# A change to a kernel

A Trainium2 kernel in raw Bass. Each change is traced through the code before it is run; then its result is given, and at the end why.

## The inputs

From the reference program:

~~~python
D_MODEL = 1024
BATCH = 1
SEQ = 256
DEPTH = 1
CHUNK = 64
D_POOL = D_MODEL // 2
POOL_WINDOWS = (2, 4, 8, 16)
POOL_GROUPS = len(POOL_WINDOWS)
POOL_GROUP_DIM = D_POOL // POOL_GROUPS
D_CONV = D_MODEL // 2
CONV_WIDTH = 3
D_IN = D_POOL + 3 * D_CONV + 2 * D_MODEL
N_KEYS = 128
N_EXPERTS = N_KEYS * N_KEYS
PEER_HEADS = 8
PEER_QUERY_DIM = 256
PEER_HALF = PEER_QUERY_DIM // 2
PEER_TOPK = 16
PEER_TOKEN_BLOCK = 128
RMS_EPS = 1e-6
A_HEADS = 8
A_HEAD_DIM = 128
IDX_HEADS = 8
IDX_DIM = 64
TOPK_MAX = 256
Q_BLOCK = 128
REL_BUCKETS = 32
REL_MAX_DIST = 128
B_HEADS = 8
B_HEAD_DIM = D_MODEL // B_HEADS
B_CHUNK = 64
C_HEADS = 4
C_QK_DIM = 256
C_V_DIM = 512
C_CHUNK = 128
N_GROUPS = 4
EXPERTS_PER_GROUP = 8
N_EXPERTS_2 = N_GROUPS * EXPERTS_PER_GROUP
EXPERT_TOPK = 2
D_EXPERT = 512
EPS = 1e-6
A_WIDTH = A_HEADS * A_HEAD_DIM
B_WIDTH = B_HEADS * B_HEAD_DIM
C_QK_WIDTH = C_HEADS * C_QK_DIM
C_V_WIDTH = C_HEADS * C_V_DIM
N_IN = sum(IN_SPLITS)
_drawn_inputs = setup_inputs
def setup_inputs(seed=0):
    out = dict(first_inputs(seed))
    for name, value in second_inputs(seed + 1).items():
        if name != "x":
            out[name + "_2"] = value
    return out
def setup_inputs(seed=0):
    import zlib
    import numpy as np
    out = dict(_drawn_inputs(seed))
    spreads = {}
    factors = {'pool_scale': 2.871,
     'rel_bias_2': 2.79,
     'norm2_g_2': 3.129,
     'hgrn_norm_g_2': 8.0,
     'router_group_b_2': 8.0,
     'router_expert_b_2': 8.0}
    for name, (base, spread) in spreads.items():
        noise = np.random.default_rng([zlib.crc32(name.encode()), seed]).standard_normal(out[name].shape)
        drawn = base * np.exp(spread * noise) if base else spread * noise
        out[name] = jnp.asarray(drawn.astype(out[name].dtype))
    for name, factor in factors.items():
        out[name] = (out[name] * factor).astype(out[name].dtype)
    return out
~~~

## The kernel

This version passes the check below. Parts that the changes do not touch are left out, as marked.

~~~python
from contextlib import ExitStack
import numpy as np
import concourse.bass as bass
from concourse import mybir
F32 = mybir.dt.float32
F32R = mybir.dt.float32r
U32 = mybir.dt.uint32
I32 = mybir.dt.int32
ALU = mybir.AluOpType
ACT = mybir.ActivationFunctionType
AX = mybir.AxisListType
# ... lines 12 to 18 stand in the diff
ATT_SCALE = float(128) ** -0.5
C_ID, C_IOTA = 0, 128
# ... lines 21 to 23 left out
class Queue:
# ... lines 25 to 27 left out
    def wait(self, *tokens):
        for t in tokens:
# ... lines 30 to 35 left out
            if self.met.get(sem.name, 0) < value:
                self.met[sem.name] = value
                self.ops.append(lambda e, s=sem, v=value: e.wait_ge(s, v))
    def last(self):
        return (self.sem, self.count) if self.count else None
    def do(self, fn, *tokens):
        if self.linked:
            self.wait(self.last())
        self.wait(*tokens)
        self.count += 1
        self.ops.append(lambda e: fn(e).then_inc(self.sem, 1))
        return (self.sem, self.count)
    def plain(self, fn, *tokens):
        self.wait(*tokens)
        self.ops.append(fn)
    def dma(self, group, fn, *tokens):
        self.wait(*tokens)
        group.count += 16
        self.ops.append(lambda e: fn(e).then_inc(group.sem, 16))
        return (group.sem, group.count)
# ... lines 56 to 58 left out
class Chunk:
    def __init__(self, n, src, cols, sems):
        self.n, self.src, self.cols, self.slot = n, src, cols, n % RING
        self.tok = (sems[n % RING], 16 * (n // RING + 1))
        self.done = None
class Bank:
    def __init__(self, ap):
        self.ap, self.free = ap, None
class Part:
    def __init__(self, chunk, view, last, eng):
        self.chunk, self.view, self.last, self.eng = chunk, view, last, eng
class Splitter:
    def __init__(self, T, A, chunk, bufs):
        self.T, self.A, self.chunk, self.bufs = T, A, chunk, bufs
        self.free = [None] * len(bufs)
        self.parts, self.taken, self.made = [], 0, 0
    def expect(self, src, engines, cut):
        c = self.chunk(src)
        c.done = []
        for q in range(4):
            if cut == "cols":
                v = c.ap.rearrange("p (k n) -> p k n", k=8)[:, :, q * 128:q * 128 + 128]
            else:
                v = c.ap[:, q * 1024:q * 1024 + 1024]
            self.parts.append(Part(c, v, q == 3, engines[q % len(engines)]))
# ... lines 84 to 97 left out
        p.tok = p.eng.do(lambda e: e.tensor_tensor(lo, p.view, hi.bitcast(F32), ALU.subtract), a, p.chunk.tok,
                         self.free[i])
        p.chunk.done = [a, p.tok] + p.chunk.done[:3]
    def give(self, p, token):
        self.free[self.parts.index(p) % PARTS] = token
def free_dims(ap, *dims):
    return bass.AP(tensor=ap.tensor, offset=ap.offset, ap=[list(ap.ap[0])] + [list(d) for d in dims])
def build(nc, a, out):
    ctx = ExitStack()
    with ctx:
        def sb(name, n, dt=F32):
            return ctx.enter_context(nc.sbuf_tensor(name, [P, n], dt))
        def sem(name):
# ... lines 111 to 117 stand in the diff
        mod_d = nc.dram_tensor("mod_scratch", [6, 1024], F32, kind="Internal").ap()
        rr_d = nc.dram_tensor("rr_scratch", [8, 512], F32, kind="Internal").ap()
        ring_sems = [sem(f"s_ring{i}") for i in range(RING)]
        V = Queue(sem("s_dve"), True)
        A = Queue(sem("s_act"), True)
        G = Queue(sem("s_pool"), True)
        T = Queue(sem("s_pe"), False)
        def group(name):
            return Group(sem("d_" + name))
        chunks = []
        def chunk(src, cols=4096):
            c = Chunk(len(chunks), src, cols, ring_sems)
            chunks.append(c)
            c.ap = ring[c.slot][:, 0:cols]
            return c
        usable = list(range(8))
        turn = [0]
        def bank():
            b = banks[usable[turn[0] % len(usable)]]
            turn[0] += 1
            return b
        scopes = [ExitStack()]
        names = [0]
        def ar(n, dt=F32):
            names[0] += 1
            return scopes[-1].enter_context(nc.sbuf_tensor(f"t{names[0]}", [P, n], dt))[:, :]
        def inner():
            scopes.append(ExitStack())
# ... lines 146 to 154 left out
        def r3(ap, n):
            return ap.rearrange("p (a b) -> p a b", a=n)
        def mm(o, l, r, start, stop):
            return lambda e: e.matmul(o, l, r, start=start, stop=stop)
        x = r3(x_t[:, :], 2)
        ident = cid[:, C_ID:C_ID + 128]
        iota = cid[:, C_IOTA:C_IOTA + 16]
        g_c = group("const")
# ... lines 163 to 168 stand in the diff
        cvw = ar(12)
        A.dma(g_c, lambda e: e.dma_start(pgw, a["pgw"]))
        A.dma(g_c, lambda e: e.dma_start(invc, a["cst"][:, C_INV:C_INV + 1024]))
        A.dma(g_c, lambda e: e.dma_start(pcs, a["pcs"]))
        A.dma(g_c, lambda e: e.dma_start(cvw, a["cvw"]))
        def row_load(q, grp, i, src, *toks):
# ... lines 175 to 192 stand in the diff
            V.do(lambda e: e.reciprocal(r, sq), *toks)
# ... lines 194 to 236 left out
        def proj_t(sp, rhs, evac, *toks):
            xh, xl = rhs
            for half in range(2):
                b = bank()
                for j in range(2):
                    p = sp.take()
                    o = b.ap[:, j * 256:j * 256 + 256]
                    for k in range(8):
                        T.plain(mm(o, p.lo[:, k, :], xh[:, k, :], k == 0, False), p.tok, b.free, *toks)
                    for k in range(8):
                        T.plain(mm(o, p.hi[:, k, :], xl[:, k, :], False, False))
                    for k in range(8):
                        f = mm(o, p.hi[:, k, :], xh[:, k, :], False, k == 7)
                        if k == 7:
                            t = T.do(f)
                        else:
                            T.plain(f)
                    sp.give(p, t)
                    if j == 1:
                        b.free = evac(half, b.ap, t)
                    yield
        def proj_n(sp, lhs, evac, *toks):
            xh, xl = lhs
            bs = [bank(), bank()]
            for q in range(4):
# ... lines 262 to 274 left out
                sp.give(p, ts[1])
                if q == 3:
# ... lines 277 to 285 stand in the diff
                b = bank()
                for k in range(nk):
                    f = mm(b.ap, lhs[:, k, tt * 128:tt * 128 + 128], w[:, k, :], k == 0, k == nk - 1)
                    if k == nk - 1:
                        t = T.do(f)
                    else:
                        T.plain(f, c.tok, b.free, *toks)
                b.free = evac(tt, b.ap, t)
            c.done = t
        hT = (r3(ar(2048, F32R), 8), r3(ar(2048, F32R), 8))
        hN_f = ar(2048)
        hN = r3(hN_f, 2)
# ... lines 298 to 300 left out
        zb, zv, aT, bT = (r3(ar(1024), 4) for _ in range(4))
        pf, cy = r3(pf_f, 4), zv
# ... lines 303 to 327 stand in the diff
            V.do(lambda e, lv=lv, d=d, lo=lo: e.tensor_tensor(
                pp[lv + 1][:, :, lo:272], pp[lv][:, lv > 0:, lo:272], pp[lv][:, lv > 0:, lo - d:272 - d], ALU.add),
# ... lines 330 to 357 left out
        sg = r3(hN_f, 8)
# ... lines 359 to 362 left out
                    def evac(half, ps, t, n=n):
                        k = A.do(lambda e: e.activation(dst[:, 4 * n + 2 * half:4 * n + 2 * half + 2, :], r3(ps, 2),
                                                        ACT.Sigmoid), t, free)
                        got.append(k)
                        return k
                    yield from proj_t(sp, hT, evac, *toks)
            return got, make()
        def branch(c, tmp, kts, blks, sgs, tsg, m0, first, *toks):
# ... lines 371 to 382 left out
            else:
                b.free = V.do(lambda e: e.tensor_tensor(tmp, sgs, r3(b.ap[:, :], 2), ALU.mult), t, tsg)
                k = V.do(lambda e: e.tensor_tensor(m_, m_, tmp, ALU.add))
            return t, k
# ... lines 387 to 393 stand in the diff
                                lambda blk, w=w, rhs=rhs: [(w[:, k, blk * 128:blk * 128 + 128], rhs[:, k, :])
# ... lines 395 to 400 stand in the diff
                return V.do(lambda e: e.tensor_tensor(x[:, tt, n * 512:n * 512 + 512],
                                                      x[:, tt, n * 512:n * 512 + 512], ps, ALU.add), t)
# ... lines 403 to 416 stand in the diff
        topf = ar(512).rearrange("p (t h k) -> p t h k", t=2, h=16)
        cand = ar(2048)
        oh = cand
        junk = cand[:, 0:1024]
        fs = ar(256)
        fp = ar(256).bitcast(U32)
        fa = ar(256).bitcast(U32)
# ... lines 424 to 433 stand in the diff
        hT = (r3(ar(2048, F32R), 8), r3(ar(2048, F32R), 8))
        sp = Splitter(T, A, chunk, split_bufs())
        for n in range(4):
            sp.expect(a["w_q"][n], [G, V], "cols")
# ... lines 438 to 450 stand in the diff
                k = copy_out(half, qT[:, 4 * n + 2 * half:4 * n + 2 * half + 2, :], r3(ps, 2), t)
                t_q.append(k)
                return k
# ... lines 454 to 457 left out
        for tt in range(2):
            for q in range(4):
                b = bank()
                for j in range(4):
# ... lines 462 to 465 left out
                    else:
                        T.plain(f, c.tok, b.free, t_q)
                t_s[tt, q] = b.free = A.do(lambda e, tt=tt, q=q, b=b: e.activation(
# ... lines 469 to 475 stand in the diff
        tops_f, topi_f, topf_f = flat(tops), flat(topi), flat(topf)
        t_idx = {}
        def picks(tt):
# ... lines 479 to 522 left out
            def expo():
                k = A.do(lambda e: e.activation(wts[:, fr], wts[:, fr], ACT.Exp), V.last())
                V.do(lambda e: e.tensor_reduce(sm[:, s0:s0 + 8], w3, AX.X, ALU.add), k)
            steps.append(expo)
# ... lines 527 to 551 stand in the diff
            s = ng[0] % NGB
# ... lines 553 to 557 left out
        def dots(c0):
            for col in range(c0, c0 + 2):
                gather(col)
                s, t = got[col]
                V.do(lambda e, s=s, col=col, hN=hN: e.tensor_tensor_reduce(
                    out=gb[s][:, 0:1024], in0=gb[s][:, 0:1024], in1=hN[:, col // 128, :], scale=1.0, scalar=0.0,
# ... lines 564 to 574 stand in the diff
                 got["act", c0])
            for col in range(c0, c0 + 2):
                s = got[col][0]
# ... lines 578 to 603 stand in the diff
        def run_t(dst, n, toks_out, fn=ACT.Copy):
            def evac(half, ps, t):
                d = dst[:, 4 * n + 2 * half:4 * n + 2 * half + 2, :]
                k = A.do(lambda e: e.activation(d, r3(ps, 2), fn), t)
                toks_out.append(k)
                return k
            return proj_t(sp, hT, evac, ht)
        def run_n(dst, n, toks_out):
            def evac(tt, ps, t):
                d = dst[:, tt, n * 512:n * 512 + 512]
                k = A.do(lambda e: e.activation(d, ps, ACT.Copy), t)
                toks_out.append(k)
                return k
            return proj_n(sp, hT, evac, ht)
        def run_silu(dst, toks_out, free, fix=None):
            def evac(tt, ps, t):
                d = dst[tt]
                k = A.do(lambda e: e.activation(d, ps, ACT.Sigmoid), t, free)
                k = V.do(lambda e: e.tensor_tensor(d, d, ps, ALU.mult), k)
                k2 = V.do(lambda e: e.tensor_tensor(r3(d, 4), r3(d, 4), fix, ALU.mult)) if fix is not None else k
                toks_out.append(k2)
                return k
# ... lines 626 to 637 left out
        GV, GG = [G, V], [G]
        wa, wb, wc = a["w_branch_a_2"], a["w_branch_b_2"], a["w_branch_c_2"]
        raw = wire([("t", w2[4], GV)] + [("t", w2[n], GG) for n in range(4)] + [("n", w2[5], GG), ("n", w2[6], GG)]
                   + [("t", w2[27], GG), ("t", w2[28], GV)] + [("raw", wa[n], "a") for n in range(2)]
                   + [("t", w2[n], GV) for n in (9, 10, 7, 8)] + [("n", w2[n], GV) for n in (11, 12)]
                   + [("n", w2[n], GG) for n in (13, 14)] + [("t", w2[n], GG) for n in (29, 30)]
                   + [("raw", wb[n], "b") for n in range(2)]
                   + [("t", w2[n], GV) for n in range(15, 19)]
# ... lines 646 to 648 left out
        def merge(cks, oT, nk, first, toks, t_sg):
            for n in range(2):
# ... lines 651 to 658 left out
                for c in cs_:
                    c.done = t
# ... lines 661 to 666 stand in the diff
        ikE, ikO = ar(256), ar(256)
# ... lines 668 to 684 left out
        ht = transposes_split(r3(hold, 2), hT[0], hT[1], 8, t_hold)
# ... lines 686 to 689 left out
        b.free = A.do(lambda e, b=b: e.activation(rrs[0:8, :], b.ap[0:8, :], ACT.Copy), t)
# ... lines 691 to 696 left out
        for tt in range(2):
            n = 128 * (tt + 1)
            for h in range(8):
                t_rev = A.dma(g_rev, lambda e, tt=tt, n=n, h=h: e.dma_start(
# ... lines 701 to 706 stand in the diff
        for k in range(8):
# ... lines 708 to 715 left out
        A.do(lambda e, b=b: e.activation(ikE[0:64, :], b.ap[0:64, 0:256], ACT.Copy), t, z1)
        b.free = t_ik = A.do(lambda e, b=b: e.activation(ikO[64:128, :], b.ap[64:128, 0:256], ACT.Copy), t, z2)
        b = bank()
        for tt in range(2):
# ... lines 720 to 729 left out
        b.free = t_iw = V.do(lambda e, b=b: e.tensor_scalar(iw, r3(b.ap[:, 0:16], 2), IDX_SCALE, None, ALU.mult), t)
        for tt in range(2):
# ... lines 732 to 765 left out
        for tt in range(2):
# ... lines 767 to 777 left out
        for tt in range(2):
# ... lines 779 to 802 left out
        for tt in range(2):
# ... lines 804 to 814 left out
        for tt in range(2):
# ... lines 816 to 842 left out
        t_m = merge(raw["a"], oaT, 8, True, t_oa, t_sg)
        toks = barrier()
# ... lines 845 to 851 left out
        masks = ar(8 * 128).bitcast(I32)
# ... lines 853 to 859 stand in the diff
        t_gb = A.dma(g_b, lambda e: e.dma_start(hg, a["hgrn_norm_g_2"][0, :].partition_broadcast(P)))
# ... lines 861 to 863 left out
        G.do(lambda e, E=E: e.memset(E, 1.0))
# ... lines 865 to 875 left out
        V.do(lambda e, bk=bk: e.tensor_tensor(b3(bk), b3(bk), om_b, ALU.mult), t_bf)
        V.do(lambda e, bk=bk: e.tensor_tensor(b3(bk), b3(bk), lb_b, ALU.add))
        t_f = V.do(lambda e, bl=bl, bk=bk: e.tensor_scalar(bl, bk, 2.0 ** -63, None, ALU.max))
        V.do(lambda e, bk=bk: e.tensor_scalar(bk, bk, -1.0, 1.0, ALU.mult, ALU.add))
# ... lines 880 to 947 left out
        V.do(lambda e, E=E, Gt=Gt, bk=bk: e.tensor_tensor(hv(Gt, 0), hv(E, 0), hv(bk, 0), ALU.mult), k, t_mm)
# ... lines 949 to 966 left out
        for tt in range(2):
# ... lines 968 to 982 left out
        V.do(lambda e, sqj=sqj, bq=bq: e.tensor_tensor(sqj, bq, bq, ALU.mult), t_on)
        h_ss, h_ms, h_sq, h_r, h_t = (sst[:, 16 * i:16 * i + 16] for i in range(5))
        V.do(lambda e, sqj=sqj: e.tensor_reduce(h_ss, r3(sqj, 16), AX.X, ALU.add))
        t_e = V.do(lambda e: e.tensor_scalar(h_ms, h_ss, 1.0 / 128, 1e-6, ALU.mult, ALU.add))
        for _ in filler:
# ... lines 988 to 990 left out
        V.do(lambda e, bq=bq: e.tensor_tensor(r3(bq, 16), r3(bq, 16), free_dims(h_r, [1, 16], [0, 128]), ALU.mult))
# ... lines 992 to 994 left out
        t_m = merge(raw["b"], obT, 8, False, t_ob, t_sg)
        toks = barrier()
# ... lines 997 to 1000 left out
        rt1, rt2 = ar(1024), ar(1024)
# ... lines 1002 to 1015 left out
        for src in (cq, ck_):
# ... lines 1017 to 1031 left out
        turned = None
# ... lines 1033 to 1058 left out
        for h in range(4):
# ... lines 1060 to 1083 left out
            t_oc += transposes(oc[i], ocT[:, 4 * h:4 * h + 4, :], 4, k)
            oc_free[i] = T.last()
# ... lines 1086 to 1105 stand in the diff
        lg = ar(72)
        sc4 = ar(96)
        s8 = ar(200)
# ... lines 1109 to 1112 left out
        sel = ar(1024)
        selT = ar(1024)
        xg = (r3(ar(4096, F32R), 8), r3(ar(4096, F32R), 8))
        gsel = ar(32)
        sgb = [ar(512) for _ in range(2)]
        hge = [ar(512) for _ in range(2)]
        hgT = [(r3(ar(512, F32R), 4), r3(ar(512, F32R), 4)) for _ in range(2)]
        bufs = split_bufs()
# ... lines 1121 to 1134 stand in the diff
            for k in range(8):
# ... lines 1136 to 1141 left out
        b.free = V.do(lambda e, b=b: e.tensor_tensor(lg3, r3(b.ap[:, 0:72], 2), free_dims(rbb, [0, 2], [1, 36]), ALU.add), t, t_go)
        gl = lg3[:, :, 0:4]
        vv = lambda o, n: free_dims(sc4[:, o:o + 1], [n, 2], [1, n])
        vb = lambda o, n: free_dims(sc4[:, o:o + 1], [1, 2], [0, n])
        gsum, gp = sc4[:, 2:4], sc4[:, 4:6]
        eqg, ohg = vv(8, 4), vv(16, 4)
        def first_one(dst, src, mx_o, n, tmp_o):
            V.do(lambda e: e.tensor_reduce(sc4[:, mx_o:mx_o + 2], src, AX.X, ALU.max))
            V.do(lambda e: e.tensor_tensor(dst, src, vb(mx_o, n), ALU.is_equal))
            rank = free_dims(iota[:, 0:1], [0, 2], [1, n])
            V.do(lambda e: e.scalar_tensor_tensor(out=dst, in0=rank, scalar=-16.0, in1=dst, op0=ALU.add, op1=ALU.mult))
            V.do(lambda e: e.tensor_reduce(sc4[:, tmp_o:tmp_o + 2], dst, AX.X, ALU.min))
            return V.do(lambda e: e.tensor_tensor(dst, dst, vb(tmp_o, n), ALU.is_equal))
# ... lines 1155 to 1162 left out
        V.do(lambda e, b=b: e.tensor_scalar(pos[:, 0:8], b.ap[:, 0:8], 1.0, None, ALU.add), t)
        V.do(lambda e: e.tensor_tensor(pos[:, 0:8], pos[:, 0:8], sc4[:, 16:24], ALU.mult))
# ... lines 1165 to 1196 stand in the diff
                    t_sel = V.do(lambda e, g=g, tt=tt: e.tensor_scalar(
# ... lines 1198 to 1202 left out
            for k in range(8):
# ... lines 1204 to 1206 left out
                q = A.do(lambda e, k=k, b=b: e.activation(xg[0][:, k, :], b.ap, ACT.Copy), t)
# ... lines 1208 to 1245 stand in the diff
                        for kk in range(2):
                            k, w = 2 * q + kk, slice(kk * 512, kk * 512 + 512)
                            T.plain(mm(b.ap, xg[0][:, k, rows], p.hi[:, w], k == 0, False), p.tok, b.free, t_xg)
                            T.plain(mm(b.ap, xg[1][:, k, rows], p.hi[:, w], False, False))
                            f = mm(b.ap, xg[0][:, k, rows], p.lo[:, w], False, k == 7)
                            if kk:
                                t = T.do(f)
                            else:
# ... lines 1254 to 1266 stand in the diff
                                                         hge[ex % 2][:, j * 128:j * 128 + 128], ident))
                    if j == 3:
                        done["t", ex] = T.do(f)
                    else:
# ... lines 1271 to 1278 stand in the diff
                        yb = y[g % 2][n]
# ... lines 1280 to 1295 left out
            def back(g):
                for tt in range(2):
                    for n in range(2):
# ... lines 1299 to 1318 stand in the diff
            T2, V2, A2 = (Queue(sem(f"s_{n}{p}"), n != "pe") for n in ("pe", "dve", "act"))
            for q in (T2, V2, A2):
                q.wait(*marks)
            sems2 = [sem(f"s_ring{i}_{p}") for i in range(RING)]
            more = []
            def chunk2(src, more=more, sems2=sems2):
                c = Chunk(len(more), src, 4096, sems2)
# ... lines 1326 to 1334 left out
            for q in (T2, V2, A2):
                q.wait(T2.last(), V2.last(), A2.last())
            rest.append((p, T2, V2, A2, more, marks))
# ... lines 1338 to 1344 stand in the diff
        block = ctx.enter_context(nc.Block())
        def run(e, ops):
            for f in ops:
                if isinstance(f, tuple):
                    p, inner = f
# ... lines 1350 to 1354 left out
        def load(e, cs, before):
            for c in cs:
# ... lines 1357 to 1363 left out
                e.dma_start(ring[c.slot][:, 0:c.cols], c.src).then_inc(c.tok[0], 16)
# ... lines 1365 to 1399 left out
    rel = np.maximum(255 - np.arange(512), 0)
# ... lines 1401 to 1419 left out
    def cols(w, cw=512):
# ... lines 1421 to 1427 left out
    aq, ak, av, iq, ik, iw, bq, bf, bi, bg, cq, ck, cv, cg, ga, gb, gc = (
        w2[:, offs[n]:offs[n + 1]] for n in range(17))
# ... lines 1430 to 1467 left out
~~~

## The check

Each version is built for the chip and then run in the instruction-level simulator with its race detector on. The run must end, and the outputs must be finite and agree with the reference within bounds. A version can fail by a data race, a semaphore race, a deadlock, NaN or inf, wrong values, a read of memory that it has not written, or a refusal by the build. The simulator fills memory that was never written with NaN and refuses most reads of bytes that still belong to an earlier tile.

## Change 1, to the kernel above

~~~diff
--- before.py
+++ after.py
@@ -12,7 +12,7 @@
 P = 128
 RING = 3
 PARTS = 4
-NGB = 6
+NGB = 9
 CAP = 128
 BIG = 3.0e38
 IDX_SCALE = float(512) ** -0.5
@@ -111,7 +111,7 @@
             return ctx.enter_context(nc.semaphore(name))
         ring = [sb(f"ring{i}", 4096) for i in range(RING)]
         x_t = sb("x", 2048)
-        grow = [sb(f"g{i}", 1024) for i in range(3)]
+        grow = [sb(f"g{i}", 1024) for i in range(4)]
         cid = sb("cid", 144)
         st = sb("st", 64)
         banks = [Bank(ctx.enter_context(nc.psum_tensor(f"ps{i}", [P, 512], F32))[:, :]) for i in range(8)]
@@ -163,6 +163,8 @@
         A.dma(g_c, lambda e: e.dma_start(x, a["x"].rearrange("b (t p) d -> p (b t) d", p=P)))
         A.dma(g_c, lambda e: e.dma_start(cid[:, :], a["cst"][:, 0:144]))
         inner()
+        hold = ar(2048)
+        inner()
         pgw = ar(512)
         invc = ar(1024)
         pcs = ar(4)
@@ -175,18 +177,23 @@
             return q.dma(grp, lambda e: e.dma_start(grow[i][:, :], src.partition_broadcast(P)), *toks)
         row_load(A, g_c, 0, a["g_mix"][0, :])
         row_load(A, g_c, 1, a["g_ffn"][0, :])
-        c_tok = row_load(A, g_c, 2, a["g_final"])
-        def rmsnorm(src, g, dst, junk, cols, *toks):
-            ss, ms, sq, r, t = (st[:, 2 * i:2 * i + 2] for i in range(5))
-            for tt in range(2):
+        cs, csg, one = ar(8), ar(8), ar(1)
+        adab = ar(512)
+        row_load(A, g_c, 2, a["g_final"])
+        A.dma(g_c, lambda e: e.dma_start(cs, a["c_2"]))
+        c_tok = A.dma(g_c, lambda e: e.dma_start(adab[0:12, :], a["ada_b_2"].rearrange("o (n c) -> (o n) c", n=12)))
+        def rmsnorm(src, g, dst, junk, cols, *toks, tiles=(0, 1)):
+            first, end = tiles[0], tiles[-1] + 1
+            ss, (ms, sq, r, t) = st[:, 0:2], (st[:, 2 * i + first:2 * i + end] for i in range(1, 5))
+            for tt in tiles:
                 s = A.do(lambda e, tt=tt: e.activation(junk, src[:, tt, :], ACT.Square,
                                                        accum_out=ss[:, tt:tt + 1]), *toks)
-            m = V.do(lambda e: e.tensor_scalar(ms, ss, 1.0 / cols, 1e-6, ALU.mult, ALU.add), s)
+            m = V.do(lambda e: e.tensor_scalar(ms, ss[:, first:end], 1.0 / cols, 1e-6, ALU.mult, ALU.add), s)
             s = A.do(lambda e: e.activation(sq, ms, ACT.Sqrt), m)
             inv_sqrt(r, sq, ms, t, s)
-            for tt in range(2):
+            for tt in tiles:
                 k = V.do(lambda e, tt=tt: e.scalar_tensor_tensor(
-                    out=dst[:, tt, :], in0=src[:, tt, :], scalar=r[:, tt:tt + 1], in1=g,
+                    out=dst[:, tt, :], in0=src[:, tt, :], scalar=st[:, 6 + tt:7 + tt], in1=g,
                     op0=ALU.mult, op1=ALU.mult), *toks)
             return k
         def inv_sqrt(r, sq, ms, t, *toks):
@@ -277,9 +284,9 @@
                     for tt in range(2):
                         bs[tt].free = evac(tt, bs[tt].ap, ts[tt])
                 yield
-        def go(gen):
+        def go(gen, beside=lambda: None):
             for _ in gen:
-                pass
+                beside()
         def proj_n32(c, lhs, nk, evac, *toks):
             w = r3(c.ap, nk)
             for tt in range(2):
@@ -303,25 +310,74 @@
         mT = r3(ar(2048), 8)
         tmp = r3(ar(512), 2)
         sp = Splitter(T, A, chunk, split_bufs())
-        for n in range(4):
+        msum = [ar(512) for _ in range(2)]
+        modr = [ar(512) for _ in range(2)]
+        c_ada = []
+        def ada_chunk():
+            c_ada.append(chunk(a["ada_w_2"][len(c_ada)]))
+        for n in range(6):
             sp.expect(a["w_in"][n], [G, V], "cols")
-        sp.expect(a["w_in"][4], [G, V], "cols")
-        sp.expect(a["w_in"][5], [G, V], "cols")
+            ada_chunk()
         c_wbp = chunk(a["wbp"])
-        sp.expect(a["w_in"][6], [G, V], "cols")
-        sp.expect(a["w_in"][7], [G, V], "cols")
+        for n in range(6, 8):
+            sp.expect(a["w_in"][n], [G, V], "cols")
+            ada_chunk()
         c_wbc = chunk(a["wbc"])
-        c_wo = [chunk(a["w_out"][n]) for n in range(2)]
+        ada_chunk()
+        ada_chunk()
+        c_wo = []
+        for n in range(2):
+            c_wo.append(chunk(a["w_out"][n]))
+            ada_chunk()
+        t_ones = G.do(lambda e: e.memset(one, 1.0))
         z1 = G.do(lambda e: e.memset(pp[0][:, :, 0:16], 0.0))
         z2 = G.do(lambda e: e.memset(cu[:, :, 0:2], 0.0))
         ht = transposes_split(hN, hT[0], hT[1], 8, rmsnorm(x, grow[0][:, :], hN, pf_f, 1024, c_tok))
+        k = A.do(lambda e: e.activation(csg, cs, ACT.Sigmoid), c_tok)
+        t_cs = V.do(lambda e: e.tensor_tensor(csg, csg, cs, ALU.mult), k)
+        g_md = [group(f"mod{i}") for i in range(2)]
+        t_om = [None, None]
+        def modulation():
+            t_am = [None, None]
+            ended = []
+            def summed(n, i):
+                b = bank()
+                T.plain(mm(b.ap[0:1, :], one, msum[i], True, False), c_ada[n].done, b.free, t_ones)
+                t_am[i] = T.do(mm(b.ap[0:1, :], ident[0:12, n:n + 1], adab[0:12, :], False, True))
+                return b
+            def stored(n, i, b):
+                b.free = A.do(lambda e: e.activation(modr[i][0:1, :], b.ap[0:1, :], ACT.Copy), t_am[i], t_om[i])
+                t_om[i] = A.dma(g_md[i], lambda e: e.dma_start(
+                    mod_d[n // 2:n // 2 + 1, n % 2 * 512:n % 2 * 512 + 512], modr[i][0:1, :]), b.free)
+            for n, c in enumerate(c_ada):
+                i, w = n % 2, r3(c.ap, 8)
+                V.do(lambda e, i=i, w=w: e.tensor_scalar(msum[i], w[:, 0, :], csg[:, 0:1], None, ALU.mult),
+                     c.tok, t_cs, t_am[i])
+                yield
+                for k in range(1, 8):
+                    c.done = V.do(lambda e, i=i, w=w, k=k: e.scalar_tensor_tensor(
+                        out=msum[i], in0=w[:, k, :], scalar=csg[:, k:k + 1], in1=msum[i], op0=ALU.mult, op1=ALU.add))
+                    if n and k == 3:
+                        ended.append(summed(n - 1, 1 - i))
+                    if n and k == 6:
+                        stored(n - 1, 1 - i, ended.pop())
+                    yield
+            yield
+            yield
+            b = summed(11, 1)
+            yield
+            stored(11, 1, b)
+        ada = modulation()
+        def pour(n=2):
+            for _ in range(n):
+                next(ada, None)
         pre = {}
         for name, dst, off in (("p", pp[0], 16), ("c", cu, 2), ("b", zb, 0), ("v", zv, 0)):
             def evac(half, ps, t, dst=dst, off=off, name=name):
                 k = copy_out(1, dst[:, 2 * half:2 * half + 2, off:off + 256], r3(ps, 2), t)
                 pre.setdefault(name, []).append(k)
                 return k
-            go(proj_t(sp, hT, evac, ht))
+            go(proj_t(sp, hT, evac, ht), pour)
         for lv in range(4):
             d = 1 << lv
             lo = 2 * d - 1
@@ -387,7 +443,7 @@
         t_m = None
         for br, (c, rhs, toks) in enumerate(((c_wbp, aT, t_a), (c_wbc, bT, t_b))):
             t_sg, make = gates(sp, sg, t_m)
-            go(make)
+            go(make, pour)
             w = r3(c.ap, 4)
             for q in range(4):
                 t, t_m = branch(c.tok, tmp,
@@ -395,6 +451,8 @@
                                                            for k in range(4)],
                                 (2 * q, 2 * q + 1), sg[:, 2 * q:2 * q + 2, :], t_sg[q],
                                 2 * q, br == 0, toks)
+                if br:
+                    pour(4)
             c.done = t
         def add_x(tt, n):
             def f(ps, t):
@@ -403,14 +461,18 @@
             return f
         for n in range(2):
             proj_n32(c_wo[n], mT, 8, lambda tt, ps, t, n=n: add_x(tt, n)(ps, t), t_m)
+            pour(8)
+        pour(100)
+        t_md = list(t_om)
         barrier()
         leave()
         inner()
-        hN = r3(ar(2048), 2)
+        hN = r3(hold, 2)
         idx_u = ar(256).bitcast(U32)
         wts = ar(256)
         act = ar(256)
-        S = ar(2 * 16 * 128).rearrange("p (t h k) -> p t h k", t=2, h=16)
+        S_f = ar(2 * 16 * 128)
+        S = S_f.rearrange("p (t h k) -> p t h k", t=2, h=16)
         S2 = ar(256)
         tops = ar(512).rearrange("p (t h k) -> p t h k", t=2, h=16)
         topi = ar(512).bitcast(U32).rearrange("p (t h k) -> p t h k", t=2, h=16)
@@ -424,10 +486,6 @@
         faf = ar(256)
         ab = [ar(256) for _ in range(2)]
         sm = ar(64)
-        cs = ar(8)
-        csg = ar(8)
-        adab = [ar(512) for _ in range(2)]
-        modr = [ar(512) for _ in range(2)]
         qT_f = ar(4096)
         qT = r3(qT_f, 16)
         inner()
@@ -438,13 +496,6 @@
         gbs = [group(f"gb{i}") for i in range(NGB)]
         t_h2 = rmsnorm(x, grow[1][:, :], hN, junk, 1024)
         ht = transposes_split(hN, hT[0], hT[1], 8, t_h2)
-        g_m = group("mod")
-        g_ab = [group(f"adab{i}") for i in range(2)]
-        g_md = [group(f"mod{i}") for i in range(2)]
-        t_cm = A.dma(g_m, lambda e: e.dma_start(cs, a["c_2"]))
-        z = [G.do(lambda e, i=i: e.memset(adab[i], 0.0)) for i in range(2)]
-        k = A.do(lambda e: e.activation(csg, cs, ACT.Sigmoid), t_cm)
-        t_cs = V.do(lambda e: e.tensor_tensor(csg, csg, cs, ALU.mult), k)
         t_q = []
         for n in range(4):
             def evac(half, ps, t, n=n):
@@ -469,7 +520,7 @@
                     S[:, tt, 4 * q:4 * q + 4, :], r3(b.ap[:, :], 4), ACT.Copy), t)
         c.done = t_qT = t
         leave()
-        gb = [qT_f[:, 0:2048], qT_f[:, 2048:4096]] + [ar(2048) for _ in range(NGB - 2)]
+        gb = [qT_f[:, 0:2048], qT_f[:, 2048:4096], S_f[:, 0:2048]] + [ar(2048) for _ in range(NGB - 3)]
         def bc(ap2, off, *dims):
             return free_dims(ap2[:, off:off + 1], *dims)
         flat = lambda ap: ap.rearrange("p t h k -> p (t h k)")
@@ -527,25 +578,24 @@
             v(lambda e: e.reciprocal(sm[:, s0 + 8:s0 + 16], sm[:, s0:s0 + 8]))
             v(lambda e: e.tensor_tensor(w3, w3, free_dims(sm[:, s0 + 8:s0 + 9], [1, 8], [0, 16]), ALU.mult))
             return steps
-        t_am = [None, None]
-        t_om = [None, None]
-        for n in range(12):
-            i = n % 2
-            t_ab = A.dma(g_ab[i], lambda e, n=n, i=i: e.dma_start(adab[i][0:1, :], a["ada_b_2"][:, n * 512:n * 512 + 512]),
-                         t_am[i], z[i])
-            c = chunk(a["ada_w_2"][n])
-            w = r3(c.ap, 8)
-            b = bank()
-            for k in range(8):
-                T.plain(mm(b.ap[0:1, :], csg[:, k:k + 1], w[:, k, :], k == 0, False), c.tok, b.free, t_cs)
-            t_am[i] = c.done = t = T.do(mm(b.ap[0:1, :], ident[:, 0:1], adab[i], False, True), t_ab)
-            b.free = A.do(lambda e, i=i, b=b: e.activation(modr[i][0:1, :], b.ap[0:1, :], ACT.Copy), t, t_om[i])
-            t_om[i] = A.dma(g_md[i], lambda e, n=n, i=i: e.dma_start(
-                mod_d[n // 2:n // 2 + 1, n % 2 * 512:n % 2 * 512 + 512], modr[i][0:1, :]), b.free)
-        t_md = list(t_om)
         for step in picks(0):
             step()
-        gfree = [t_qT] * NGB
+        t_S0 = V.last()
+        g_r = [group(f"row{i}") for i in range(4)]
+        k0 = row_load(A, g_r[0], 0, a["norm1_g_2"][0, :], t_h2)
+        k1 = row_load(A, g_r[1], 1, mod_d[1, :], t_h2, t_md)
+        t_sh = row_load(A, g_r[3], 3, mod_d[0, :], t_md)
+        def scale_rows(s_row, g_row, *toks):
+            return V.do(lambda e: e.scalar_tensor_tensor(
+                out=grow[s_row][:, :], in0=grow[s_row][:, :], scalar=1.0, in1=grow[g_row][:, :],
+                op0=ALU.add, op1=ALU.mult), *toks)
+        scale_rows(1, 0, k0, k1)
+        def finish(tt):
+            rmsnorm(x, grow[2][:, :], x, junk, 1024, V.last(), tiles=(tt,))
+            rmsnorm(x, grow[1][:, :], hN, junk, 1024, V.last(), tiles=(tt,))
+            rows = hN[:, tt, :]
+            return V.do(lambda e: e.tensor_tensor(rows, rows, grow[3][:, :], ALU.add), t_sh)
+        gfree = [t_qT, t_qT, t_S0] + [t_qT] * (NGB - 3)
         ng = [0]
         got = {}
         def gather(col):
@@ -564,11 +614,11 @@
                     op0=ALU.mult, op1=ALU.add, accum_out=act[:, col:col + 1]), t)
             got["act", c0] = A.do(lambda e: e.activation(act[:, c0:c0 + 2], act[:, c0:c0 + 2], ACT.Gelu), V.last())
         later = picks(1)
+        n_later = len(later)
         dots(0)
         for c0 in range(0, 256, 2):
-            for _ in range(3):
-                if later:
-                    later.pop(0)()
+            while later and len(later) > n_later - n_later * (c0 + 2) // 120:
+                later.pop(0)()
             if c0 + 2 < 256:
                 dots(c0 + 2)
             V.do(lambda e, c0=c0: e.tensor_tensor(wts[:, c0:c0 + 2], wts[:, c0:c0 + 2], act[:, c0:c0 + 2], ALU.mult),
@@ -578,26 +628,16 @@
                 gfree[s] = V.do(lambda e, s=s, col=col: e.scalar_tensor_tensor(
                     out=x[:, col // 128, :], in0=gb[s][:, 1024:2048], scalar=wts[:, col:col + 1],
                     in1=x[:, col // 128, :], op0=ALU.mult, op1=ALU.add))
-        t_x = rmsnorm(x, grow[2][:, :], x, junk, 1024, V.last())
-        g_r = [group(f"row{i}") for i in range(3)]
-        def modulated(norm, sc_row, sh_row, dst, junk, *toks):
-            k0 = row_load(A, g_r[0], 0, norm, V.last())
-            k1 = row_load(A, g_r[1], 1, mod_d[sc_row, :], V.last(), t_md)
-            k2 = row_load(A, g_r[2], 2, mod_d[sh_row, :], V.last(), t_md)
-            V.do(lambda e: e.scalar_tensor_tensor(out=grow[1][:, :], in0=grow[1][:, :], scalar=1.0,
-                                                  in1=grow[0][:, :], op0=ALU.add, op1=ALU.mult), k0, k1)
-            rmsnorm(x, grow[1][:, :], dst, junk, 1024, *toks)
-            for tt in range(2):
-                k = V.do(lambda e, tt=tt: e.tensor_tensor(dst[:, tt, :], dst[:, tt, :], grow[2][:, :], ALU.add), k2)
-            return k
+            if c0 == 126:
+                finish(0)
+        t_hold = finish(1)
         w2 = a["w_in_2"]
         barrier()
         leave()
         inner()
         hT = (r3(ar(2048, F32R), 8), r3(ar(2048, F32R), 8))
-        mT_f, hold = ar(2048), ar(2048)
-        mT, sg = r3(mT_f, 8), r3(hold, 8)
-        t_hold = modulated(a["norm1_g_2"][0, :], 1, 0, r3(hold, 2), mT_f[:, 0:1024], t_x)
+        mT = r3(ar(2048), 8)
+        sg = r3(hold, 8)
         rel = ar(512)
         tmp = r3(rel, 2)
         sp = Splitter(T, A, chunk, split_bufs())
@@ -661,6 +701,10 @@
             return k
         inner()
         toks = [T.last(), A.last(), V.last(), G.last()]
+        t_gt1 = row_load(A, g_r[0], 0, mod_d[2, :], toks)
+        k1 = row_load(A, g_r[1], 1, mod_d[4, :], toks)
+        t_sh = row_load(A, g_r[2], 2, mod_d[3, :], toks)
+        k3 = row_load(A, g_r[3], 3, a["norm2_g_2"][0, :], toks)
         aq_f, ak_f = ar(2048), ar(2048)
         aq, ak = r3(aq_f, 8), r3(ak_f, 8)
         iq = r3(ar(1024), 4)
@@ -701,6 +745,8 @@
                     bias[tt][:, h, :], bass.AP(tensor=rr_d.tensor, offset=h * 512 + 128 - tt * 128,
                                                ap=[[1, 128], [1, n]])), t_rr)
         t_aq, t_av, t_iq, t_oa = [], [], [], []
+        t_rows = scale_rows(1, 3, k1, k3)
+        t_gf = row_load(A, g_r[3], 3, a["final_norm_g_2"], t_rows)
         go(run_t(iq, 0, t_iq))
         w3h, w3l = r3(wsh, 8), r3(wsl, 8)
         b = bank()
@@ -853,7 +899,7 @@
         lbt = ar(40)
         hg = ar(128)
         bls = ar(8)
-        sst = ar(96)
+        sst = ar(80)
         g_b = group("hgrn")
         A.dma(g_b, lambda e: e.dma_start(masks, a["masks"]), toks)
         A.dma(g_b, lambda e: e.dma_start(lbt[:, 0:8], a["hgrn_lb_raw_2"]))
@@ -1086,20 +1132,29 @@
         t_sg, make_c = gates(sp, sg, t_m, ht)
         go(make_c)
         t_m = merge(raw["c"], ocT, 16, False, t_oc, t_sg)
-        k0 = row_load(A, g_r[0], 0, mod_d[2, :], V.last())
-        for n in range(2):
-            def evac(tt, ps, t, n=n):
-                k = V.do(lambda e: e.tensor_tensor(rel, ps, grow[0][:, n * 512:n * 512 + 512], ALU.mult), t, k0)
-                V.do(lambda e: e.tensor_tensor(x[:, tt, n * 512:n * 512 + 512], x[:, tt, n * 512:n * 512 + 512],
-                                               rel, ALU.add))
-                return k
-            proj_n32(raw["o"][n], mT, 8, evac, t_m)
+        hN = r3(hold, 2)
+        for tt in range(2):
+            for n in range(2):
+                b = bank()
+                c, w = raw["o"][n], r3(raw["o"][n].ap, 8)
+                for k in range(8):
+                    f = mm(b.ap, mT[:, k, tt * 128:tt * 128 + 128], w[:, k, :], k == 0, k == 7)
+                    if k == 7:
+                        c.done = t = T.do(f)
+                    else:
+                        T.plain(f, c.tok, b.free, t_m)
+                xs = x[:, tt, n * 512:n * 512 + 512]
+                b.free = V.do(lambda e, b=b, n=n: e.tensor_tensor(
+                    rel, b.ap, grow[0][:, n * 512:n * 512 + 512], ALU.mult), t, t_gt1)
+                V.do(lambda e, xs=xs: e.tensor_tensor(xs, xs, rel, ALU.add))
+            rmsnorm(x, grow[1][:, :], hN, rt1, 1024, V.last(), tiles=(tt,))
+            t_hn = V.do(lambda e, tt=tt: e.tensor_tensor(hN[:, tt, :], hN[:, tt, :], grow[2][:, :], ALU.add), t_sh)
+        t_g2 = row_load(A, g_r[0], 0, mod_d[5, :], V.last())
         leave()
         toks = barrier()
         leave()
         inner()
         hT = r3(ar(2048), 8)
-        hN = r3(ar(2048), 2)
         junk = ar(1024)
         rw = ar(8 * 36)
         rbb = ar(36)
@@ -1121,14 +1176,12 @@
         yg = [ar(1024) for _ in range(2)]
         ytmp = ar(512)
         ctx.callback(leave)
+        ctx.callback(leave)
         g_o = group("moe")
         A.dma(g_o, lambda e: e.dma_start(rw, a["rw"]), toks)
         A.dma(g_o, lambda e: e.dma_start(cm, a["cst"][:, C_MOE:C_MOE + 384]))
         t_go = A.dma(g_o, lambda e: e.dma_start(rbb, a["rb"][0, :].partition_broadcast(P)))
-        t_hn = modulated(a["norm2_g_2"][0, :], 4, 3, hN, junk)
         ht = transposes(hN, hT, 8, t_hn)
-        t_g2 = row_load(A, g_r[0], 0, mod_d[5, :], V.last())
-        t_gf = row_load(A, g_r[1], 1, a["final_norm_g_2"], V.last())
         b = bank()
         rw3 = r3(rw, 8)
         for tt in range(2):
@@ -1165,32 +1218,34 @@
         V.do(lambda e: e.tensor_scalar(pos[:, 0:8], pos[:, 0:8], -1.0, None, ALU.add))
         b.free = V.do(lambda e, b=b: e.tensor_reduce(cnt[:, 0:1], b.ap[:, 8:12], AX.X, ALU.max))
         t_many = V.do(lambda e: e.tensor_copy(many, cnt[:, 0:1]))
-        V.do(lambda e: e.tensor_tensor(eqg, gl, vb(0, 4), ALU.subtract))
-        k = A.do(lambda e: e.activation(sc4[:, 8:16], sc4[:, 8:16], ACT.Exp), V.last())
-        V.do(lambda e: e.tensor_reduce(gsum, eqg, AX.X, ALU.add), k)
-        V.do(lambda e: e.reciprocal(gp, gsum))
-        el = free_dims(lg[:, 4:5], [36, 2], [1, 8], [8, 4])
-        prod = s8[:, 0:64]
-        V.do(lambda e: e.tensor_tensor(free_dims(prod, [32, 2], [4, 8], [1, 4]), el,
-                                       free_dims(sc4[:, 16:17], [4, 2], [0, 8], [1, 4]), ALU.mult))
-        ing = r3(s8[:, 64:80], 2)
-        V.do(lambda e: e.tensor_reduce(s8[:, 64:80], free_dims(prod, [4, 16], [1, 4]), AX.X, ALU.add))
-        oh1, oh2, in2 = r3(s8[:, 80:96], 2), r3(s8[:, 96:112], 2), r3(s8[:, 112:128], 2)
-        first_one(oh1, ing, 26, 8, 28)
-        V.do(lambda e: e.scalar_tensor_tensor(out=in2, in0=oh1, scalar=-BIG, in1=ing, op0=ALU.mult, op1=ALU.add))
-        first_one(oh2, in2, 30, 8, 32)
-        gex, den, w1 = sc4[:, 34:36], sc4[:, 36:38], sc4[:, 38:40]
-        k = V.do(lambda e: e.tensor_tensor(gex, sc4[:, 30:32], sc4[:, 26:28], ALU.subtract))
-        k = A.do(lambda e: e.activation(gex, gex, ACT.Exp), k)
-        V.do(lambda e: e.tensor_scalar(den, gex, 1.0, None, ALU.add), k)
-        V.do(lambda e: e.reciprocal(w1, den))
-        V.do(lambda e: e.tensor_tensor(w1, w1, gp, ALU.mult))
-        V.do(lambda e: e.tensor_tensor(gex, gex, w1, ALU.mult))
-        V.do(lambda e: e.tensor_tensor(oh1, oh1, vb(38, 8), ALU.mult))
-        V.do(lambda e: e.tensor_tensor(oh2, oh2, vb(34, 8), ALU.mult))
-        t_gate = V.do(lambda e: e.tensor_tensor(oh1, oh1, oh2, ALU.add))
+        def gating():
+            V.do(lambda e: e.tensor_tensor(eqg, gl, vb(0, 4), ALU.subtract))
+            k = A.do(lambda e: e.activation(sc4[:, 8:16], sc4[:, 8:16], ACT.Exp), V.last())
+            V.do(lambda e: e.tensor_reduce(gsum, eqg, AX.X, ALU.add), k)
+            V.do(lambda e: e.reciprocal(gp, gsum))
+            el = free_dims(lg[:, 4:5], [36, 2], [1, 8], [8, 4])
+            prod = s8[:, 0:64]
+            V.do(lambda e: e.tensor_tensor(free_dims(prod, [32, 2], [4, 8], [1, 4]), el,
+                                           free_dims(sc4[:, 16:17], [4, 2], [0, 8], [1, 4]), ALU.mult))
+            ing = r3(s8[:, 64:80], 2)
+            V.do(lambda e: e.tensor_reduce(s8[:, 64:80], free_dims(prod, [4, 16], [1, 4]), AX.X, ALU.add))
+            oh1, oh2, in2 = r3(s8[:, 80:96], 2), r3(s8[:, 96:112], 2), r3(s8[:, 112:128], 2)
+            first_one(oh1, ing, 26, 8, 28)
+            V.do(lambda e: e.scalar_tensor_tensor(out=in2, in0=oh1, scalar=-BIG, in1=ing, op0=ALU.mult, op1=ALU.add))
+            first_one(oh2, in2, 30, 8, 32)
+            gex, den, w1 = sc4[:, 34:36], sc4[:, 36:38], sc4[:, 38:40]
+            k = V.do(lambda e: e.tensor_tensor(gex, sc4[:, 30:32], sc4[:, 26:28], ALU.subtract))
+            k = A.do(lambda e: e.activation(gex, gex, ACT.Exp), k)
+            V.do(lambda e: e.tensor_scalar(den, gex, 1.0, None, ALU.add), k)
+            V.do(lambda e: e.reciprocal(w1, den))
+            V.do(lambda e: e.tensor_tensor(w1, w1, gp, ALU.mult))
+            V.do(lambda e: e.tensor_tensor(gex, gex, w1, ALU.mult))
+            V.do(lambda e: e.tensor_tensor(oh1, oh1, vb(38, 8), ALU.mult))
+            V.do(lambda e: e.tensor_tensor(oh2, oh2, vb(34, 8), ALU.mult))
+            return V.do(lambda e: e.tensor_tensor(oh1, oh1, oh2, ALU.add))
         y = [[banks[4], banks[5]], [banks[6], banks[7]]]
         usable[:] = [0, 1, 2, 3]
+        t_gate = []
         def experts(T, V, A, chunk, first, engines):
             for g in range(4):
                 for tt in range(2):
@@ -1208,38 +1263,45 @@
                 b.free = V.do(lambda e, k=k, b=b: e.tensor_tensor(xg[1][:, k, :], b.ap, xg[0][:, k, :].bitcast(F32),
                                                                   ALU.subtract), q)
                 t_xg.append(b.free)
-            b = bank()
-            for g in range(4):
-                for tt in range(2):
-                    f = mm(b.ap[:, g * 8:g * 8 + 8], sel[:, tt * 512 + g * 128:tt * 512 + g * 128 + 128],
-                           s8[:, 80 + 8 * tt:88 + 8 * tt], tt == 0, tt == 1)
-                    if g == 3 and tt:
-                        t = T.do(f)
-                    else:
-                        T.plain(f, b.free, t_gate)
-            b.free = t_gs = V.do(lambda e, b=b: e.tensor_copy(gsel, b.ap[:, 0:32]), t)
-            for q in range(2):
-                b = bank()
-                for j in range(4):
-                    g, tt = 2 * q + j // 2, j % 2
-                    f = (lambda e, b=b, j=j, g=g, tt=tt: e.transpose(
-                        b.ap[:, j * 128:j * 128 + 128], sel[:, tt * 512 + g * 128:tt * 512 + g * 128 + 128], ident))
-                    if j == 3:
-                        t = T.do(f)
-                    else:
-                        T.plain(f, b.free)
-                b.free = t_st = V.do(lambda e, q=q, b=b: e.tensor_copy(selT[:, q * 512:q * 512 + 512], b.ap[:, :]), t)
             done = {}
             sp = Splitter(T, A, chunk, bufs)
             for src, ex in ([("eg", 0), ("eu", 0)] + [(src, ex + (src != "ed")) for ex in range(32)
                                                       for src in ("eg", "eu", "ed") if ex + (src != "ed") < 32]):
                 sp.expect(a[src][ex], engines, "rows")
-            def up(ex):
+            def places():
+                if not t_gate:
+                    t_gate.append(gating())
+                b = bank()
+                for g in range(4):
+                    for tt in range(2):
+                        f = mm(b.ap[:, g * 8:g * 8 + 8], sel[:, tt * 512 + g * 128:tt * 512 + g * 128 + 128],
+                               s8[:, 80 + 8 * tt:88 + 8 * tt], tt == 0, tt == 1)
+                        if g == 3 and tt:
+                            t = T.do(f)
+                        else:
+                            T.plain(f, b.free, t_gate)
+                b.free = done["gs"] = V.do(lambda e, b=b: e.tensor_copy(gsel, b.ap[:, 0:32]), t)
+                for q in range(2):
+                    b = bank()
+                    for j in range(4):
+                        g, tt = 2 * q + j // 2, j % 2
+                        f = (lambda e, b=b, j=j, g=g, tt=tt: e.transpose(
+                            b.ap[:, j * 128:j * 128 + 128], sel[:, tt * 512 + g * 128:tt * 512 + g * 128 + 128], ident))
+                        if j == 3:
+                            t = T.do(f)
+                        else:
+                            T.plain(f, b.free)
+                    b.free = done["st"] = V.do(lambda e, q=q, b=b: e.tensor_copy(selT[:, q * 512:q * 512 + 512], b.ap[:, :]), t)
+            def up(ex, between):
                 g = ex // 8
                 hb, sb_ = hge[ex % 2], sgb[ex % 2]
                 got = []
                 rows = slice(g * 128, g * 128 + 128)
-                for _ in range(2):
+                for part in range(2):
+                    if part:
+                        (bg_, tg), = got
+                        bg_.free = k_s = A.do(lambda e: e.activation(sb_, bg_.ap, ACT.Silu), tg, done.get(("h", ex - 2)))
+                        between()
                     b = bank()
                     for q in range(4):
                         p = sp.take()
@@ -1254,13 +1316,11 @@
                                 T.plain(f)
                         sp.give(p, t)
                     got.append((b, t))
-                (bg_, tg), (bu_, tu) = got
-                bg_.free = k = A.do(lambda e: e.activation(sb_, bg_.ap[:, :], ACT.Silu), tg, done.get(("h", ex - 2)))
+                bu_, tu = got[1]
                 bu_.free = done["h", ex] = V.do(lambda e: e.scalar_tensor_tensor(
                     out=hb, in0=sb_, scalar=gsel[:, ex:ex + 1], in1=bu_.ap[:, :], op0=ALU.mult, op1=ALU.mult),
-                    k, tu, t_gs, done.get(("t", ex - 2)))
-            def down(ex):
-                g = ex // 8
+                    k_s, tu, done["gs"], done.get(("t", ex - 2)))
+            def turned(ex):
                 b = bank()
                 for j in range(4):
                     f = (lambda e, b=b, j=j: e.transpose(b.ap[:, j * 128:j * 128 + 128],
@@ -1271,8 +1331,12 @@
                         T.plain(f, b.free, done["h", ex])
                 hh, hl = hgT[ex % 2]
                 k = A.do(lambda e, b=b: e.activation(hh, r3(b.ap, 4), ACT.Copy), done["t", ex], done.get(("d", ex - 2)))
-                b.free = t_h = V.do(lambda e, b=b: e.tensor_tensor(hl, r3(b.ap, 4), hh.bitcast(F32), ALU.subtract),
-                                    k, done.get(("d", ex - 2)))
+                b.free = done["hT", ex] = V.do(lambda e, b=b: e.tensor_tensor(
+                    hl, r3(b.ap, 4), hh.bitcast(F32), ALU.subtract), k, done.get(("d", ex - 2)))
+            def down(ex):
+                g = ex // 8
+                hh, hl = hgT[ex % 2]
+                t_h = done["hT", ex]
                 for k in range(4):
                     p = sp.take()
                     for n in range(2):
@@ -1299,20 +1363,22 @@
                         b = bank()
                         done["s", g] = t = T.do(mm(
                             b.ap[:, :], selT[:, g * 256 + tt * 128:g * 256 + tt * 128 + 128],
-                            yg[g % 2][:, n * 512:n * 512 + 512], True, True), b.free, done["y", g], t_st)
+                            yg[g % 2][:, n * 512:n * 512 + 512], True, True), b.free, done["y", g], done["st"])
                         xs = x[:, tt, n * 512:n * 512 + 512]
                         b.free = V.do(lambda e, b=b, n=n: e.tensor_tensor(
                             ytmp, b.ap[:, :], grow[0][:, n * 512:n * 512 + 512], ALU.mult), t, t_g2)
                         V.do(lambda e, xs=xs: e.tensor_tensor(xs, xs, ytmp, ALU.add))
-            up(0)
+            up(0, places)
             for ex in range(32):
                 if ex < 31:
-                    up(ex + 1)
+                    up(ex + 1, lambda: turned(ex))
+                else:
+                    turned(ex)
                 down(ex)
                 if ex % 8 == 1 and ex > 8:
                     back(ex // 8 - 1)
             back(3)
-        experts(T, V, A, chunk, 0, [G, V, V])
+        experts(T, V, A, chunk, 0, [V])
         rest = []
         for p in range(1, 256 // CAP):
             marks = [q.last() for q in (T, V, A, G)]
@@ -1338,7 +1404,7 @@
             for q, q2 in ((T, T2), (V, V2), (A, A2)):
                 q.ops.append((p, q2.ops))
         t_x = V.last()
-        t_f = rmsnorm(x, grow[1][:, :], hN, junk, 1024, t_x, t_gf)
+        t_f = rmsnorm(x, grow[3][:, :], hN, junk, 1024, t_x, t_gf)
         g_out = group("out")
         t_out = A.dma(g_out, lambda e: e.dma_start(out.rearrange("b (t p) d -> p (b t) d", p=P), hN), t_f)
         A.wait(t_out)
~~~

### Trace

1. Hunks in diff order.
- NGB 6→9. `grow` gets a fourth row (4 KiB).
- A `hold` tile (8 KiB) sits in an outer scope. `cs, csg, one, adab` are allocated up front.
- `rmsnorm` gains `tiles`. `go` gains `beside`.
- The modulation vectors are now built on V, with one ones-matmul and one bias matmul each, interleaved into the first mixer. The ring order is now w0,a0,w1,a1,….
- The expert-retrieval phase keeps `hN` in `hold`, uses `S_f[:, 0:2048]` as gather slot 2, loads rows early, and calls `finish(0)`/`finish(1)`.
- The second block's rows are preloaded. `sst` is 80 columns.
- The output projection runs token tile outermost, followed by the norm.
- The MoE defers `gating`/`places`, moves `turned` into `up`, and splits on V only. The final norm reads `grow[3]`.

2. Space, first phase. Fixed: 3·16384 + 8192 + 16384 + 576 + 256 = 74560, and `hold` makes 82752. Constants: 2048 + 4096 + 16 + 48 + 68 + 2048 give 91076. hT 16384, hN 8192, four tiles 16384, mT 8192, tmp 2048, msum and modr 8192 give 150468. Split buffers, if 4 pairs of 1024 words, add 32768 → 183236. `pf_f`, `pp` and `cu` are left out; from their uses about 4096 + 15232 + 4128 → 206692. That is under about 208 KiB, but partly estimated.

3. Space elsewhere. Retrieval reaches about 140352 after `qT_f`, then 6·8192 = 49152 → 189504. The MoE totals near 200 KB. The second branch gains 4096 from `grow` and loses 64 from `sst`; the five printed slices `16 * i` end at 80, so `sst` still covers them. That branch's full total cannot be formed.

4. Does the new ring order deadlock? Indices: w_n=2n and a_n=2n+1 up to 11, wbp 12, w6 13, a6 14, w7 15, a7 16, wbc 17, a8 18, a9 19, wo0 20, a10 21, wo1 22, a11 23. Load n needs chunk n−3 done. `proj_t` yields four times per weight and `pour` takes two steps, so eight steps. One ada chunk is also eight steps (first multiply plus k=1..7), so a_n is fully issued by the end of w_n.
- First: w2 (4), split ahead during w1, needs a0 (1), which is issued.
- Middle: w6 (13), split ahead during w5, needs w5's splits (10), and the in-order load of 12 needs a4 (9), issued in w4.
- w7 (15), during w6, needs wbp (12), whose T token belongs to the first branch pass.
- wbc (17) needs a6 (14), poured in w6. a8 (18) needs w7, a9 (19) needs a7, and wo0 (20) needs wbc. a10 (21) needs a8; a11 (23) needs wo0, used before `pour(8)`.
Steps: 32+16+16+16+16 = 96 = 12·8, and `pour(100)` finishes the tail. No cycle.

5. Modulation hazards. `msum[i]` is rewritten with wait `t_am[i]`, set for n−2 at k==3 of n−1. The Trainium skill's TensorE page says MATMULs complete in program order, so the bias matmul's token covers the ones-matmul. `modr[i]` is written after `t_om[i]`. Could the pending PSUM bank be handed out again before `stored`? Three steps separate `summed` from `stored`, in which other code takes only a few of eight banks, so `b.free` is set in time. At each `pour` boundary that is a multiple of eight steps nothing is pending.

6. Values. `adab[0:12]` holds bias row n on partition n, and `ident[0:12, n:n+1]` selects it with start False on the same output. msum sums csg·w over k per partition and `one` sums partitions: the old product in another order. `one` comes from G's memset (`t_ones`). `adab` is in group `g_c`; `c_tok` is that group's final count, reached through V's `t_cs`.

7. The last `modr` DMA may be in flight at `leave()`, and `barrier`'s lines are left out. By step 2 `modr` lies near 198–207 KB, while retrieval tiles end near 189.5 KB; later scopes begin after `t_md` has been waited on through `row_load`. No overlapping write is seen.

8. `rmsnorm` tiles: tile 1 uses st columns 1, 3, 5, 7, 9; `scalar=st[:, 6 + tt:7 + tt]` is column 7, the column `r` takes. For both tiles the slices equal the old ones. A rewrites `ss` only after its Sqrt waited for V's read.

9. Gather slot 2 is `S_f[:, 0:2048]`, exactly tile 0 of S. `gfree` gives `t_S0`, V's last after all steps of `picks(0)`. The body of `picks` is partly left out, but its argument is the tile; slots 3 to 8 wait `t_qT`, after the matmuls reading that scope.

10. `finish(0)` at c0=126. Is `junk` (part of `cand`) still wanted by `picks(1)`? At c0=118 the bound is n_later − n_later·120//120 = 0, so every step has been issued, and `V.last()` covers them. Columns 126 and 127 have updated `x[:, 0, :]` before the call, and all dots with `hN[:, 0, :]` are earlier on linked V. Later work touches tile 1 only. Late binding of `t_sh` is harmless because both calls precede its rebinding.

11. Rows. grow[1] is overwritten after `t_h2`, its last reader. mod rows wait `t_md`, both groups. In the attention scope, `toks` contains V.last, after `finish(1)` read rows 1, 2, 3. `t_gf` waits `t_rows`, after `scale_rows(1, 3, k1, k3)`. Each `g_r` group has its earlier count consumed before the next DMA: row0's k0 by V before `toks`, row3's k3 before `t_gf`, and `t_gt1` before `t_g2` (V.last). No ambiguous count. Unseen lines using `grow` as scratch cannot be judged.

12. Output projection. Both `o` chunks are held over both tiles; `c.done` ends with tile 1's token. `hN` is `hold`, whose `sg` readers are V operations earlier in order. `rt1` is a live tile of the branch until `leave()`, and A waits `V.last()` before writing it. The order of x, gate, norm and shift matches the old one.

13. MoE. `up(0, places)`: gate on one of four banks, `places` takes three, and the up matmul returns to the first, with `bg_.free = k_s` already set. `gs` and `st` are written before `up` and `back` read them. `gating` runs once; its sc4 inputs and ohg stay, and the pos multiply precedes it on V. `turned(ex)` precedes `down(ex)`, waits on `("d", ex - 2)`, and `hb` waits on `("t", ex - 2)`, issued in `up(ex - 1)`. Take order eg, eu, ed matches `expect`. V-only splitting waits only on earlier-issued tokens and earlier chunks.

14. Scopes: one more `inner()` at the start, matched by the second `ctx.callback(leave)`.

15. Nothing fails on the printed lines. The riskiest new access is slot 2 over S tile 0, closed by `gfree = [t_qT, t_qT, t_S0]`; next is the ring order, closed by eight steps against eight. Residual risk is space in the left-out scopes and unseen uses of `grow` or S. The forecast is that it passes.

Verdict before the run: it passes the check (chance of passing: 80 in 100).

### Result

The version passed the check.

## Why change 1 passed

A near version failed with a data race:

~~~text
PsumBankConflict: PSUM bank conflict (core 0): Activation READ(ps3) and the earlier PE WRITE(ps3) both use PSUM bank 3, partitions 0-31, and nothing orders them: the earlier instruction is PE instruction #4652 and engine Activation is only synchronized with PE instructions through #4646.
Prior Instruction I-6530 :  PE Matmult out=[dt.float32@ps3_set:[[512, 128], [1, 512]]] in=[dt.float32r@t163_set+512:[[1024, 128], [1, 512]], dt.float32r@t145_set+3584:[[4096, 128], [1, 128]]] start_tensor_calc=False stop_tensor_calc=True tile_size=(128, 128) tile_position=(0, 0)  update:S[s_pe]++1
[cut]
~~~

From that version to this one:

~~~diff
--- before.py
+++ after.py
@@ -1300,4 +1300,6 @@
                 for part in range(2):
                     if part:
+                        (bg_, tg), = got
+                        bg_.free = k_s = A.do(lambda e: e.activation(sb_, bg_.ap, ACT.Silu), tg, done.get(("h", ex - 2)))
                         between()
                     b = bank()
@@ -1315,9 +1317,8 @@
                         sp.give(p, t)
                     got.append((b, t))
-                (bg_, tg), (bu_, tu) = got
-                bg_.free = k = A.do(lambda e: e.activation(sb_, bg_.ap[:, :], ACT.Silu), tg, done.get(("h", ex - 2)))
+                bu_, tu = got[1]
                 bu_.free = done["h", ex] = V.do(lambda e: e.scalar_tensor_tensor(
                     out=hb, in0=sb_, scalar=gsel[:, ex:ex + 1], in1=bu_.ap[:, :], op0=ALU.mult, op1=ALU.mult),
-                    k, tu, done["gs"], done.get(("t", ex - 2)))
+                    k_s, tu, done["gs"], done.get(("t", ex - 2)))
             def turned(ex):
                 b = bank()
~~~

The easiest place to break is `up(0, places)`. `usable[:] = [0, 1, 2, 3]` leaves four banks. The gate product takes one, `places` takes three (one for `gsel`, two for `selT`), so the up product's `bank()` returns the gate's bank. Of the tokens the up matmuls wait for (`p.tok`, `b.free`, `t_xg`), only `b.free` speaks for that bank.

`bg_.free = k_s = A.do(lambda e: e.activation(sb_, bg_.ap, ACT.Silu), ...)` stands before `between()`, so `b.free` already names the Silu read when the up matmuls are issued. In the near version this activation came after both products. `b.free` was then stale, and PE could write the up product over the gate bank, while the Silu's own tokens reached only to `tg`. The message puts Activation's order at #4646, six short of #4652 and as many as the matmuls of one weight part, so the last up matmul was not covered.

The message names an Activation READ of ps3 against a PE WRITE of ps3. The matmult has `stop_tensor_calc=True` and a stationary offset of 3584 = 7·512, that is k = 7 and group 0. The pair is likely the Silu of expert 0 and the last up matmul: later experts use `turned`, which takes one bank, so no wrap falls between gate and up.

The rule is the code's bank rotation plus the Trainium skill's PSUM page: engines must be kept apart by bank and quadrant.

On a chip. No chip run of this version is shown, and a pass in the simulator leaves that open.

The trace in hindsight. The forecast was right. Step 13 decided it: "places takes three, the up matmul returns to the first, with `bg_.free = k_s` already set". Step 15 ranked the gather slot over S as the riskiest access; the near run broke at this bank reuse instead. The sums recount: 206692, 189504 and 96 = 12·8. Steps 2 and 3 rested partly on left-out tile sizes, step 7 on the left-out `barrier`, steps 9 and 11 on left-out lines of `picks` and of possible `grow` uses. The result settles space; it settles ring order and those accesses for the simulator only.

To carry over. When a callback that takes banks is placed between two products sharing a small bank rotation, count the banks to see whether the second product returns to the first's bank, and check that its `free` token, set at issue time, already names the last reader.
